# A change to a kernel

A Trainium2 kernel in raw Bass. Each change is traced through the code before it is run; then its result is given, and at the end why.

## The inputs

From the reference program:

~~~python
D_MODEL = 1024
BATCH = 1
SEQ = 256
DEPTH = 1
CHUNK = 128
N_SGU_GROUPS = 8
SGU_WIDTH = D_MODEL
SGU_GROUP_DIM = SGU_WIDTH // N_SGU_GROUPS
N_HEADS = 8
HEAD_DIM = 128
ATTN_WIDTH = N_HEADS * HEAD_DIM
Q_BLOCK = 128
D_FF = -(-8 * D_MODEL // (3 * 256)) * 256
EPS = 1e-6
_IN_SIZES = (SGU_WIDTH, SGU_WIDTH, ATTN_WIDTH, ATTN_WIDTH, ATTN_WIDTH, D_MODEL, D_MODEL, N_HEADS)
IN_WIDTH = sum(_IN_SIZES)
IN_SPLITS = tuple(int(s) for s in np.cumsum(_IN_SIZES)[:-1])
GRID_W = 64
N_MEM = 256
HEAD_DIM_2 = 64
MIX_WIDTH = D_MODEL
POOL_WIDTH = MIX_WIDTH // 4
POOL_WINDOWS = (2, 4, 8, 16)
POOL_GROUP = POOL_WIDTH // len(POOL_WINDOWS)
MLSTM_WIDTH = MIX_WIDTH // 4
MLSTM_HEADS = MLSTM_WIDTH // HEAD_DIM_2
MLSTM_CHUNK = 128
MLSTM_CONV = 5
ATTN_Q_WIDTH = MIX_WIDTH // 2
ATTN_Q_HEADS = ATTN_Q_WIDTH // HEAD_DIM_2
ATTN_KV_HEADS = ATTN_Q_HEADS // 4
ATTN_KV_WIDTH = ATTN_KV_HEADS * HEAD_DIM_2
ROPE_THETA = 10000.0
IN_COLS = sum(IN_SPLITS_2)
CA_HEADS = 4
N_EXPERTS = 16
def setup_inputs(seed=0):
    out = dict(first_inputs(seed))
    for name, value in second_inputs(seed + 1).items():
        if name != "x":
            out[name + "_2"] = value
    return out
def setup_inputs(seed=0):
    import zlib
    import numpy as np
    out = dict(_drawn_inputs(seed))
    spreads = {}
    factors = {'norm_mix_g_2': 2.904,
     'pool_scale_2': 4.181,
     'mlstm_norm_g_2': 6.765,
     'q_norm_g_2': 8.0,
     'k_norm_g_2': 8.0,
     'norm_mem_g_2': 8.0,
     'norm_ffn_g_2': 3.372}
    for name, (base, spread) in spreads.items():
        noise = np.random.default_rng([zlib.crc32(name.encode()), seed]).standard_normal(out[name].shape)
        drawn = base * np.exp(spread * noise) if base else spread * noise
        out[name] = jnp.asarray(drawn.astype(out[name].dtype))
    for name, factor in factors.items():
        out[name] = (out[name] * factor).astype(out[name].dtype)
    return out
~~~

## The kernel

This version passes the check below. Parts that the changes do not touch are left out, as marked.

~~~python
from contextlib import ExitStack
import concourse.bass as bass
from concourse import mybir
F32 = mybir.dt.float32
F32R = mybir.dt.float32r
U8 = mybir.dt.uint8
U32 = mybir.dt.uint32
ACT = mybir.ActivationFunctionType
ALU = mybir.AluOpType
AX = mybir.AxisListType
P = 128
T = 256
D = 1024
KD = 8
# ... lines 15 to 18 left out
EPS = 1e-6
NEG = -1e30
SC = P ** -0.5
U_VA, U_Q, U_K = (0, 2), (4, 8), (6, 10)
U_GB, U_VS, U_GA, U_U, U_OUT, U_CK = 12, 16, 20, 24, 28, 32
U_UP = tuple(34 + 6 * (f // 4) + f % 4 for f in range(16)) + tuple(range(58, 64))
U_DOWN = tuple(38 + 6 * (f // 4) + f % 4 // 2 for f in range(16)) + tuple(64 + i // 2 for i in range(6))
# ... lines 26 to 31 stand in the diff
              (2, 2), (4, 2), (11, 1), (20, 2), (6, 2), (0, 2))
class Signal:
    def __init__(self, sem):
        self.sem, self.count, self.value = sem, 0, {}
    def up(self, *names):
        self.count += 1
        for name in names:
            self.value[name] = self.count
        return self.sem, 1
    def at(self, *names):
        return self.sem, max(self.value.get(name, 0) for name in names)
    def so_far(self):
        return self.sem, self.count
class Count:
# ... lines 46 to 49 left out
    memset = affine_select = max = max_index = match_replace = dma_start = nop = op
# ... lines 51 to 58 left out
def build(nc, ctx, io, out):
# ... lines 60 to 66 left out
    def at(kb):
        return int((kb - 0.5) * 1024)
    def low(kb):
        return int(kb * 1024)
    X = place("X", [P, 2, D], F32, 0)
    CON = place("CON", [P, NCON], F32, low(8))
# ... lines 73 to 144 left out
    HS = place("HS", [P, 2, T], F32, at(190))
# ... lines 146 to 162 left out
    OTH = place("OTH", [P, 4, T], F32R, at(23))
    OTL = place("OTL", [P, 4, T], F32R, at(27))
# ... lines 165 to 170 left out
    AFF = place("AFF", [P, 2, 16], F32, low(10.5))
    COLS = place("COLS", [P, 2, 16], F32, low(10.625))
# ... lines 173 to 181 left out
    ORDER = place("ORDER", [P, 384], F32, at(17))
    CMP = place("CMP", [P, T], F32, at(18.5))
# ... lines 184 to 198 left out
    PB = [ctx.enter_context(nc.psum_tensor(f"PB{i}", [P, 512], F32)) for i in range(8)]
    ident = CON[:, 0:128]
# ... lines 201 to 209 left out
    cols = iter(range(256))
    def small(n=1):
        c = [next(cols) for _ in range(n)]
        return SM[:, c[0]:c[0] + n]
    prod, turn, mixd, moe = (Signal(sem(n)) for n in ("s_product", "s_turned", "s_mixed", "s_expert"))
    hi, act = Signal(sem("s_high")), Signal(sem("s_activated"))
    lo, vec = Signal(sem("s_low")), Signal(sem("s_formed"))
    lop, gps = Signal(sem("s_low_pool")), Signal(sem("s_pooled"))
# ... lines 218 to 232 left out
    halves = [slice(0, 512), slice(512, 1024)]
    tiles = [slice(0, P), slice(P, T)]
    wfv = WFR[:, 0:T].rearrange("p (k c) -> p k c", k=KD)
    gwv = [w[:, :].rearrange("p (k c) -> p k c", k=KD) for w in (GWH, GWL)]
    def row(name, n):
# ... lines 238 to 240 left out
    def half(i):
        return slice(64 * (i % 2), 64 * (i % 2) + 64)
    def raw_in(u):
        return s_w[u % NRAW], 16 * (u // NRAW + (u % NRAW > 1))
    def piece_at(p):
        u, c = p // 4, slice(512 * (p % 4), 512 * (p % 4) + 512)
        return RAW[u % NRAW][:, c], SPH[u % NSPLIT][:, c], SPL[u % NSPLIT][:, c]
    def with_gain(p):
        if p < 16:
            return [(slice(0, 512), GCOL[:, p % 8:p % 8 + 1])]
        if p < GAINED:
            return [(slice(256 * i, 256 * i + 256), GCOL[:, 2 * (p % 4) + i:2 * (p % 4) + i + 1]) for i in range(2)]
        if 4 * U_CQ <= p < 4 * U_CQ + 8:
            return [(slice(0, 512), GMEM[:, p - 4 * U_CQ:p - 4 * U_CQ + 1])]
        return []
    def unit_at(u, nk):
        return (SPH[u % NSPLIT][:, :].rearrange("p (k c) -> p k c", k=nk),
                SPL[u % NSPLIT][:, :].rearrange("p (k c) -> p k c", k=nk))
    ss = {n: [small(), small()] for n in ("x0", "x1", "po0", "po1", "pr0", "pr1", "fo0", "fo1", "mi0", "mi1", "me0", "me1", "ro0", "ro1")}
    rn = {n: small() for n in ss}
    first_act = small()
    fox_small = [[small(2) for _ in range(3)] for _ in range(8)]
    vsum = small(4)
    vn_small = [[small() for _ in range(3)] for _ in range(2)]
    rot_small = [[small(10), small(10)] for _ in range(2)]
    at_small = [[small(4), small(4)] for _ in range(4)]
    sv_small = [small(4) for _ in range(4)]
# ... lines 268 to 274 stand in the diff
        pair = io["wgu"][2 * e + g // 2] if g < 4 else io["wdn"][e]
        return pair[:, 4 * UNIT * (g % 2):4 * UNIT * (g % 2) + 4 * UNIT]
    def chunk_at(n):
        g, q = divmod(n, 4)
        return RING[SLOT_OF[g]][:, UNIT * q:UNIT * q + UNIT]
    def chunk_in(e, n, late=0):
# ... lines 281 to 293 left out
    def tensor(e):
# ... lines 295 to 300 left out
        def mm3(out_, lh, ll, rh, rl, first, final):
            e.matmul(out_, ll, rh, start=first, stop=False)
            e.matmul(out_, lh, rl, start=False, stop=False)
            return e.matmul(out_, lh, rh, start=False, stop=final)
        def wblock(u, s, bank, ah, al, *names):
            hv, lv = unit_at(u, KD)
            for k in range(KD):
                need_piece(4 * u + k // 2)
                c = slice(s * P, (s + 1) * P)
                i = mm3(PB[bank][:, 0:T], hv[:, k, c], lv[:, k, c], ah[:, k, :], al[:, k, :], k == 0, k == KD - 1)
            i.then_inc(*prod.up(*names, *([("unit", u)] if s == 1 else [])))
        def wide(u, s, bank, *names, rows=XT, high=XTH):
            hv, lv = unit_at(u, KD)
# ... lines 314 to 319 left out
            i.then_inc(*prod.up(*names, *([("unit", u)] if s == 1 else [])))
        def rk(u, k, xk, bank, ah, al, tile, first, final):
            need_piece(4 * u + k)
            hv, lv = unit_at(u, 4)
            x = tiles[tile]
            return mm3(PB[bank][:, :], ah[:, xk, x], al[:, xk, x], hv[:, k, :], lv[:, k, :], first, final)
        def rtile(u, bank, tile, input_at, name, ah=XTH, al=XTL, between=None):
            for j in range(2):
# ... lines 328 to 330 left out
                if j == 0:
                    if tile == 1:
                        i.then_inc(*prod.up(("unit", u)))
                    if between:
                        between()
            i.then_inc(*prod.up(name, *([("unit", u + 1)] if tile == 1 else [])))
        def turn_tile(src, tile, banks, waits, frees, name):
            for j in range(2):
                e.wait_ge(*waits[j])
                if frees:
                    e.wait_ge(*frees[j])
                for k in range(4 * j, 4 * j + 4):
                    i = e.transpose(PB[banks[j]][:, (k % 4) * P:(k % 4 + 1) * P], src[:, tile, k * P:(k + 1) * P], ident)
                i.then_inc(*turn.up((name, tile, j)))
        e.wait_ge(*gps.at("warm"))
        for _ in range(13):
# ... lines 347 to 353 left out
        for half_ in range(2):
            for j in range(2):
                for k, t in [(k, t) for k in range(4) for t in range(2)]:
# ... lines 357 to 359 left out
                    if k == 3 and (j or t):
                        i.then_inc(*prod.up(*([("va", half_, t)] if j else []), *([("unit", U_VA[half_] + j)] if t else [])))
# ... lines 362 to 378 left out
        def fox_turn(h):
# ... lines 380 to 384 left out
            i.then_inc(*turn.up(("fox", h)))
# ... lines 386 to 481 left out
        def ffn_down(f, t, *names):
            u, kk, x = U_DOWN[f], f % 2, tiles[t]
            hv, lv = unit_at(u, 4)
# ... lines 485 to 609 left out
        def memory_values(q):
            c, t = divmod(q, 2)
            u = U_CV + c
            hv, lv = unit_at(u, KD)
# ... lines 614 to 637 left out
        def out2(t, n, ks):
            for k in ks:
# ... lines 640 to 645 left out
                if k == 7:
                    i.then_inc(*prod.up(("out2", t, n), *([("unit", u)] if t else [])))
                elif k == 3 and t:
                    i.then_inc(*prod.up(("unit", u)))
# ... lines 650 to 660 left out
        for b in range(2):
            for t in range(2):
                i = e.transpose(PB[b][:, tiles[t]], HS[:, t, b * P:(b + 1) * P], ident)
            i.then_inc(*turn.up(("hs", b)))
# ... lines 665 to 668 left out
        turn_tile(X, 0, (0, 1), [vec.at(("add", 0, j)) for j in range(2)], [vec.at(("ct", 6 + j)) for j in range(2)], "cross")
        out2(1, 1, range(2, 8))
        QB, TB, SB = (4, 6), (5, 7), ((0, 1), (2, 3))
        def ca_turn_query(t):
# ... lines 673 to 676 left out
            i.then_inc(*turn.up(("ca_q", t)))
# ... lines 678 to 684 left out
        def ca_turn(t):
            for j in range(2):
# ... lines 687 to 691 left out
                i.then_inc(*turn.up(("ca_p", t, j)))
# ... lines 693 to 698 left out
        def ca_query(t, ks):
            for k in ks:
# ... lines 701 to 703 left out
                if k == 7:
                    i.then_inc(*prod.up(("ca_q", t), *([("unit", U_CQ + 1)] if t else [])))
                elif k == 3 and t:
                    i.then_inc(*prod.up(("unit", U_CQ)))
        def ca_out(t, n, ks):
            u = U_CO + n
            for k in ks:
                if n == k == 0:
                    e.wait_ge(*vec.at(("ca_o", t)))
                i = rk(u, k, k, SB[t][n], OTH, OTL, t, k == 0, k == 3)
                if k == 3:
                    i.then_inc(*prod.up(("ca_out", t, n), *([("unit", u)] if t else [])))
        e.wait_ge(*act.at(("attn_pt", 3, 0)))
        ca_query(0, range(4))
        turn_tile(X, 1, (2, 3), [vec.at(("add", 1, j)) for j in range(2)], [vec.at(("add", 0, n)) for n in range(2)], "cross")
# ... lines 719 to 729 left out
        ca_out(0, 0, range(4))
        ca_out(0, 1, (0,))
        ca_turn(1)
        ca_out(0, 1, (1,))
        ca_values(1)
        ca_out(0, 1, (2, 3))
        def keep_busy(b, n):
            for _ in range(n):
                e.matmul(PB[b][:, 0:P], ident, ident, start=True, stop=True)
        def router_parts(t):
            for k in range(KD):
                if k == 0:
                    e.wait_ge(*(vec.at(("ht", t))))
                elif k == 4:
                    e.wait_ge(*(act.at(("ht", t))))
                c = k % 4
                i = e.matmul(PB[4 + t][32 * c:32 * c + 32, 0:P], RWG[:, k, :], HT[:, k, tiles[t]], start=k < 4, stop=k >= 4)
            i.then_inc(*mixd.up(("parts", t)))
# ... lines 748 to 763 stand in the diff
                e.wait_ge(*vec.at(("res", 1, 0)))
# ... lines 765 to 771 stand in the diff
            else:
                e.wait_ge(*gps.at(("places", q)))
            if q > 1:
                e.wait_ge(*vec.at(("sel", q - 2)))
            e.matmul(PB[5 + 2 * (q % 2)][:, 0:P], ONER[:, :], BD[:, q, :, :].rearrange("p e c -> p (e c)"),
                     start=True, stop=True).then_inc(*mixd.up(("places", q)))
# ... lines 778 to 782 left out
        def gather_first(k):
# ... lines 784 to 786 left out
            for t in range(2):
                i = e.matmul(PB[b][:, 0:32], X[:, t, k * P:(k + 1) * P], SEL0[:, t, :], start=t == 0, stop=t == 1)
            i.then_inc(*moe.up(("first", k)))
        def gather(x):
            e.wait_ge(*(vec.at(("y", x - 2, 2)) if x > 1 else vec.at("cols")))
            for k in range(KD):
                for t in range(2):
                    i = e.matmul(PB[3][:, 32 * k:32 * k + 32], X[:, t, k * P:(k + 1) * P], SEL[:, t, 32 * x:32 * x + 32], start=t == 0, stop=t == 1)
            i.then_inc(*moe.up(("gather", x)))
        def expert_in(x, k):
            if x == 0:
                e.wait_ge(*act.at(("xs", 0, k)))
            elif k == 0:
                e.wait_ge(*vec.at(("xs", x)))
# ... lines 801 to 807 stand in the diff
                i.then_inc(*moe.up(("chunk", x, n)))
                if x == 0 and n == 0:
                    gather_first(1)
        def expert_hidden(x):
            if x == 15:
                e.wait_ge(*act.at(("gf", 1)))
                keep_busy(3, 5)
            e.wait_ge(*vec.at(("sgm", x)))
            e.wait_ge(*(vec.at("sel0") if x == 0 else act.at(("gf", 0)) if x == 15 else vec.at(("y", x - 1, 3))))
            for j in range(4):
                i = e.transpose(PB[2][:, j * P:(j + 1) * P], SG[:, j * P:(j + 1) * P], ident)
            i.then_inc(*turn.up(("sg", x)))
# ... lines 820 to 839 left out
        def combine(x, m):
            g, c = GT[x % 2], slice(T * (m % 2), T * (m % 2) + T)
# ... lines 842 to 868 left out
        i.then_inc(*moe.up("cols"))
        gather(1)
        for x in range(16):
            if x:
                expert_in(x, 0)
                combine(x - 1, 3)
                for k in range(1, KD):
# ... lines 876 to 878 left out
                    if x == 15:
                        if k == 5:
                            e.wait_ge(*gps.at("ones"))
                            e.wait_ge(s_gf, 16)
                            for i in range(2):
                                e.matmul(PB[2 + i][:, :], ONES[:, :], FROW[:, halves[i]], start=True, stop=True).then_inc(*moe.up(("gf", i)))
# ... lines 885 to 905 left out
    def scalar(e):
        done = [0]
        def high(n):
            for _ in range(n):
# ... lines 910 to 917 left out
                elif q == 0:
                    e.wait_ge(*raw_in(u))
                    if u >= NSPLIT:
                        e.wait_ge(*prod.at(("unit", u - NSPLIT)))
                if p == 4 * U_CQ:
                    e.wait_ge(s_gmem, 16)
                src, h, _ = piece_at(p)
# ... lines 925 to 1001 left out
        def joined(dst, bank, name, scale=1.0):
# ... lines 1003 to 1024 left out
        def fox_scores(h):
            i = h % 2
            nm, rs, _ = fox_small[h]
# ... lines 1028 to 1059 left out
        for h in range(2):
            high(8)
            for t in range(2):
                e.wait_ge(*prod.at(("vs", h, t)))
                e.activation(XN[:, t, halves[h]], PB[2 - 2 * h + t][:, :], ACT.Gelu_apprx_tanh,
                             accum_out=vsum[:, 2 * t + h:2 * t + h + 1]).then_inc(*act.up(("vs", t, h)))
        for t in range(2):
            nmu, ms, _ = vn_small[t]
# ... lines 1068 to 1218 left out
        def taps(b):
# ... lines 1220 to 1223 left out
            for j in range(1, 5):
                if b == 3:
                    e.wait_ge(*gps.at(("tap", 1, j)))
                e.activation(TAP[j - 1][:, :], CI[:, b, j:j + T], ACT.Copy, scale=CW[:, b, j:j + 1]).then_inc(*act.up(("tap", b, j)))
        def attn_scores(i):
            nm, rs = at_small[i]
            e.wait_ge(*vec.at(("attn_m", i)))
            if i > 1:
                e.wait_ge(*turn.at(("attn", i - 2, 1)))
            for j in range(2):
                for t in range(2):
                    n = 2 * j + t
                    e.activation(SP_[2 * (i % 2) + j][:, t * T:t * T + T], PB[2 + 2 * (i % 2) + j][:, t * T:t * T + T], ACT.Exp, scale=0.125,
                                 bias=nm[:, n:n + 1], accum_out=rs[:, n:n + 1]).then_inc(*act.up(("attn_e", i, n)))
# ... lines 1238 to 1242 left out
        def attn_turn(i):
            for j in range(2):
                e.wait_ge(*turn.at(("attn", i, j)))
# ... lines 1246 to 1253 left out
        for pr, bank in ((0, 1), (1, 0)):
# ... lines 1255 to 1260 left out
        for pr in range(2):
            e.activation(CTH[:, pr, :], PB[1][:, T * pr:T * pr + T], ACT.Copy, scale=PSC[:, pr:pr + 1]).then_inc(*act.up(("ct", pr)))
# ... lines 1263 to 1268 left out
        for b in (1, 3):
            e.wait_ge(*gps.at(("tap", b, 4)))
            e.activation(QK[:, b, :], CO[:, b, :], ACT.Tanh, scale=0.5).then_inc(*act.up(("qk", b)))
# ... lines 1272 to 1291 left out
        e.activation(HQ[:, :, :], HS[:, :, :], ACT.Square).then_inc(*act.up("hq"))
# ... lines 1293 to 1299 left out
        def cross_squares(t):
            for h in range(2):
# ... lines 1302 to 1304 left out
                e.activation(XJ[:, :], X[:, t, halves[h]], ACT.Square, scale=1.0 / 32, accum_out=ss[f"me{t}"][h]).then_inc(*act.up((f"me{t}", h)))
# ... lines 1306 to 1308 left out
        for j in range(2):
            high_turned(1, j, 2 + j, XQH, turn.at(("cross", 1, j)), "xq")
        high(2)
        QB, TB, SB = (4, 6), (5, 7), ((0, 1), (2, 3))
        def ca_query(t):
            e.wait_ge(*prod.at(("ca_q", t)))
            e.wait_ge(*gps.at(("r", f"me{t}")))
            e.activation(QR[:, :, tiles[t]], PB[QB[t]][:, :].rearrange("p (h c) -> p h c", h=4), ACT.Copy, scale=rn[f"me{t}"]).then_inc(*act.up(("ca_q", t)))
        def ca_turn_query(t):
            e.wait_ge(*turn.at(("ca_q", t)))
            e.activation(CQ[:, :, tiles[t]], PB[TB[t]][:, :].rearrange("p (h c) -> p h c", h=4), ACT.Copy).then_inc(*act.up(("ca_qt", t)))
        def ca_scores(t):
            nm, rs = ca_small[t]
            for j in range(2):
                e.wait_ge(*vec.at(("ca_m", t, j)))
                for h in (2 * j, 2 * j + 1):
                    e.activation(CP[:, 2 * h:2 * h + 2, tiles[t]], PB[SB[t][j]][:, (h % 2) * T:(h % 2) * T + T].rearrange("p (s c) -> p s c", s=2),
                                 ACT.Exp, scale=SC, bias=nm[:, h:h + 1], accum_out=rs[:, h:h + 1]).then_inc(*act.up(("ca_e", t, h)))
        def ca_turn(t):
            for j in range(2):
                e.wait_ge(*turn.at(("ca_p", t, j)))
                e.activation(CPT[:, t, 2 * j:2 * j + 2, :], PB[SB[t][j]][:, :].rearrange("p (h c) -> p h c", h=2), ACT.Copy).then_inc(*act.up(("ca_pt", t, j)))
        def ca_values(t):
            e.wait_ge(*mixd.at(("ca_v", t)))
            e.activation(OTH[:, :, tiles[t]], PB[QB[t]][:, :].rearrange("p (h c) -> p h c", h=4), ACT.Copy).then_inc(*act.up(("ca_o", t)))
# ... lines 1334 to 1337 left out
        ca_scores(0)
        ca_query(1)
        ca_turn(0)
        ca_turn_query(1)
        ca_values(0)
# ... lines 1343 to 1356 stand in the diff
            e.activation(LP[t][:, :], PB[4 + t][:, 0:P], ACT.Copy).then_inc(*act.up(("parts", t)))
# ... lines 1358 to 1370 stand in the diff
            e.activation(XS[0][:, k, :], PB[3 + 3 * (k % 2)][:, 0:32], ACT.Copy, scale=RG[:, k:k + 1]).then_inc(*act.up(("xs", 0, k)))
        def expert_hidden(x):
            e.wait_ge(*moe.at(("chunk", x, 15)))
            if x:
                e.wait_ge(*turn.at(("sg", x - 1)))
            e.activation(SG[:, :], PB[0][:, :], ACT.Silu).then_inc(*act.up(("sg", x)))
            e.wait_ge(*turn.at(("sg", x)))
# ... lines 1378 to 1380 left out
        def expert_out(x, m):
# ... lines 1382 to 1386 left out
            if (x, m) == (0, 0):
                e.wait_ge(*vec.at("cols"))
            e.activation(YH[m % 2][:, :], PB[3 - m % 2][:, 0:T], ACT.Copy, scale=COLS[:, 1, x:x + 1]).then_inc(*act.up(("y", x, m)))
# ... lines 1390 to 1394 left out
        for x in range(16):
# ... lines 1396 to 1398 left out
            if x == 15:
                e.wait_ge(*moe.at(("chunk", 15, 11)))
                for i in range(2):
                    e.wait_ge(*moe.at(("gf", i)))
                    e.activation(GF[:, halves[i]], PB[2 + i][:, :], ACT.Copy).then_inc(*act.up(("gf", i)))
# ... lines 1404 to 1406 left out
        def part_squares(t, m, at_, before):
            c = slice(0, 512) if m == 1 else slice(0, T)
            e.wait_ge(*at_)
            e.wait_ge(*before)
            e.activation(SG[:, c], PB[4 + 2 * t + m // 2][:, c], ACT.Square, scale=1.0 / 32, accum_out=MS3[:, t, m - 1:m]).then_inc(*act.up(("part", t, m)))
# ... lines 1412 to 1418 left out
        e.wait_ge(*act.at(("part", 1, 2)))
        e.activation(SG[:, 0:T], PB[0][:, T:2 * T], ACT.Square, scale=1.0 / 32, accum_out=MS3[:, 0, 2:3]).then_inc(*act.up(("part", 0, 3)))
        e.wait_ge(*gps.at("r_all"))
        e.activation(YG[:, 0, 0:512], YG[:, 0, 0:512], ACT.Copy, scale=r_all[:, 0:1]).then_inc(*act.up("out"))
        e.wait_ge(*act.at("out"))
        e.dma_start(out[0:P, 0:512], YG[:, 0, 0:512]).then_inc(s_out, 16)
    def vector(e):
# ... lines 1426 to 1440 left out
        def low_turned(t, j, bank, h, l, name):
            ps = PB[bank][:, :].rearrange("p (k c) -> p k c", k=4)
            e.wait_ge(*act.at((name, t, j)))
            e.tensor_tensor(l[:, 4 * j:4 * j + 4, tiles[t]], ps, h[:, 4 * j:4 * j + 4, tiles[t]].bitcast(F32), ALU.subtract).then_inc(*vec.up((name, t, j)))
        def mean_square(name, *at_):
            m = ss[name]
            for a in at_:
                e.wait_ge(*a)
            e.scalar_tensor_tensor(out=m[0], in0=m[0], scalar=EPS, in1=m[1], op0=ALU.add, op1=ALU.add).then_inc(*vec.up(("ms", name)))
        def prenorm(t, name, g, gain_value, out_name):
# ... lines 1451 to 1454 left out
            for h in range(2):
                c = halves[h]
                e.scalar_tensor_tensor(out=XN[:, t, c], in0=X[:, t, c], scalar=rn[name], in1=G[g][:, c], op0=ALU.mult, op1=ALU.mult).then_inc(*vec.up((out_name, t, h)))
        def postnorm(t, name, g, gain_value, out_name):
            if t == 0:
                e.wait_ge(s_g[g], gain_value)
            for h in range(2):
                e.wait_ge(*act.at((name, h)))
                e.tensor_tensor(XN[:, t, halves[h]], PB[4 + 2 * t + h][:, :], G[g][:, halves[h]], ALU.mult).then_inc(*vec.up())
            mean_square(name)
            e.wait_ge(*gps.at(("r", name)))
            for h in range(2):
                c = halves[h]
                e.scalar_tensor_tensor(out=X[:, t, c], in0=XN[:, t, c], scalar=rn[name], in1=X[:, t, c], op0=ALU.mult, op1=ALU.add).then_inc(*vec.up((out_name, t, h)))
        def low_block(k):
            e.wait_ge(*act.at(("xr", k)))
            e.tensor_tensor(XRL[:, k, :].rearrange("p (t c) -> p t c", t=2), XR[:, k // 2, :, k % 2, :],
                            XRH[:, k, :].rearrange("p (t c) -> p t c", t=2).bitcast(F32), ALU.subtract).then_inc(*vec.up(("xr", k)))
        def low_pair(pr):
            e.wait_ge(*act.at(("xr", 2 * pr)))
            e.tensor_tensor(XRL[:, 2 * pr:2 * pr + 2, :].rearrange("p k (t c) -> p k t c", t=2), XR[:, pr, :, :, :].rearrange("p t k c -> p k t c"),
                            XRH[:, 2 * pr:2 * pr + 2, :].rearrange("p k (t c) -> p k t c", t=2).bitcast(F32),
                            ALU.subtract).then_inc(*vec.up(("xr", 2 * pr), ("xr", 2 * pr + 1)))
# ... lines 1478 to 1503 left out
        def joined(dst, bank, name, scale=1.0):
# ... lines 1505 to 1523 left out
        def fox_scores(h):
            i, S = h % 2, PB[4 + h % 2]
            nm, rs, ri = fox_small[h]
# ... lines 1527 to 1573 left out
        for t in range(2):
            nmu, ms, r = vn_small[t]
# ... lines 1576 to 1635 left out
            e.tensor_tensor(g[:, :], g[:, :], PB[b0][:, 0:T], ALU.add).then_inc(*vec.up(("up", f, 0)))
            e.wait_ge(*act.at(("up", f, 1)))
            e.tensor_tensor(v[:, :], v[:, :], PB[b0 + 1][:, 0:T], ALU.add).then_inc(*vec.up(("up", f, 1)))
# ... lines 1639 to 1666 left out
        def rotary_squares(t):
            ms, _ = rot_small[t]
# ... lines 1669 to 1672 left out
        def rotary(t):
            _, r = rot_small[t]
# ... lines 1675 to 1733 left out
        def attn_scores(i):
            nm, _ = at_small[i]
# ... lines 1736 to 1740 left out
        def attn_norm(i):
            _, rs = at_small[i]
# ... lines 1743 to 1772 left out
        def scan_values(h):
# ... lines 1774 to 1781 left out
            e.wait_ge(*vec.so_far())
            e.tensor_tensor(rv, ov[:, :, :, 64], rv, ALU.max).then_inc(*vec.up())
            e.wait_ge(*vec.so_far())
            e.reciprocal(rd, rd).then_inc(*vec.up())
            e.wait_ge(*vec.so_far())
            e.tensor_tensor(HN[:, :, :], PB[1][:, 0:260].rearrange("p (c e) -> p c e", c=4)[:, :, 0:64],
                            rd.unsqueeze(2).to_broadcast([P, 4, 64]), ALU.mult).then_inc(*vec.up(("hn", h)))
            e.wait_ge(*vec.so_far())
# ... lines 1790 to 1795 left out
        for pr in range(2):
            e.scalar_tensor_tensor(out=CTL[:, pr, :], in0=PB[1][:, T * pr:T * pr + T], scalar=PSC[:, pr:pr + 1], in1=CTH[:, pr, :].bitcast(F32),
                                   op0=ALU.mult, op1=ALU.subtract).then_inc(*vec.up(("ct", pr)))
# ... lines 1799 to 1824 left out
        ms, r = hs_small
        hv = HS[:, :, :].rearrange("p t (h c) -> p (t h) c", c=64)
        e.wait_ge(*act.at("hq"))
        e.tensor_reduce(ms, HQ[:, :, :].rearrange("p t (h c) -> p (t h) c", c=64), AX.X, ALU.add).then_inc(*vec.up())
        e.wait_ge(*vec.so_far())
        e.tensor_scalar(ms, ms, 4.0 / 64, 4 * EPS, op0=ALU.mult, op1=ALU.add).then_inc(*vec.up("hs_ms"))
        low(4)
        e.wait_ge(*gps.at("hs"))
        e.tensor_tensor(hv, hv, r.unsqueeze(2).to_broadcast([P, 8, 64]), ALU.mult).then_inc(*vec.up())
        e.wait_ge(*vec.so_far())
# ... lines 1835 to 1839 left out
        def add_tile(t, bank, kind, name, ns=range(2)):
            for n in ns:
                e.wait_ge(*prod.at((kind, t, n)))
                e.tensor_tensor(X[:, t, halves[n]], X[:, t, halves[n]], PB[bank + n][:, :], ALU.add).then_inc(*vec.up((name, t, n)))
        add_tile(0, 2, "out2", "add")
# ... lines 1845 to 1847 left out
        add_tile(1, 6, "out2", "add")
        mean_square("me0", act.at(("me0", 1)))
# ... lines 1850 to 1853 left out
        mean_square("me1", act.at(("me1", 1)))
        QB, SB = (4, 6), ((0, 1), (2, 3))
        def ca_scores(t):
            nm, rs = ca_small[t]
            for j in range(2):
                c = nm[:, 2 * j:2 * j + 2]
                e.wait_ge(*mixd.at(("ca_s", t, j)))
                e.tensor_reduce(c, PB[SB[t][j]][:, :].rearrange("p (h s) -> p h s", h=2), AX.X, ALU.max).then_inc(*vec.up())
                e.wait_ge(*vec.so_far())
                e.tensor_scalar(c, c, -SC, None, op0=ALU.mult).then_inc(*vec.up(("ca_m", t, j)))
            for j in range(2):
                r = rs[:, 2 * j:2 * j + 2]
                e.wait_ge(*act.at(("ca_e", t, 2 * j + 1)))
                e.reciprocal(r, r).then_inc(*vec.up())
                e.wait_ge(*vec.so_far())
                for h in (2 * j, 2 * j + 1):
                    a = CP[:, 2 * h:2 * h + 2, tiles[t]]
                    e.tensor_scalar(a, a, rs[:, h:h + 1], None, op0=ALU.mult).then_inc(*vec.up(("ca_p", t, h)))
        def ca_values(t):
            e.wait_ge(*act.at(("ca_o", t)))
            e.tensor_tensor(OTL[:, :, tiles[t]], PB[QB[t]][:, :].rearrange("p (h c) -> p h c", h=4), OTH[:, :, tiles[t]].bitcast(F32), ALU.subtract).then_inc(*vec.up(("ca_o", t)))
        ca_scores(0)
        ca_values(0)
        ca_scores(1)
        add_tile(0, 0, "ca_out", "res", (0,))
        ca_values(1)
        add_tile(0, 0, "ca_out", "res", (1,))
# ... lines 1881 to 1921 stand in the diff
            w = e.tensor_scalar(SEL0[:, t, :], COUNT, rank[:, t:t + 1], rn[f"ro{t}"], op0=ALU.is_equal, op1=ALU.mult)
        w.then_inc(*vec.up("sel0"))
        tables = [PB[4][0:16, 0:T], AFT[0][:, :], AFT[1][:, :], AFT[0][:, :]]
        e.wait_ge(*turn.at(("aff", 1)))
        for q in range(4):
            s8 = slice(8 * q, 8 * q + 8)
# ... lines 1928 to 1930 left out
            e.wait_ge(*vec.so_far())
# ... lines 1932 to 1936 left out
        e.wait_ge(*vec.so_far())
        e.tensor_tensor(BD[:, 3, :, :], IDXF[:, s8].unsqueeze(1).to_broadcast([16, 16, 8]),
                        ident[0:16, 0:16].unsqueeze(2).to_broadcast([16, 16, 8]), ALU.mult).then_inc(*vec.up(("places", 3)))
        for q in range(4):
            place_of = PB[5 + 2 * (q % 2)][:, 0:P].rearrange("p (e c) -> p e c", e=16)
            e.wait_ge(*mixd.at(("places", q)))
            for t in range(2):
                dst = SEL[:, t, :].rearrange("p (e c) -> p e c", e=16)[:, :, 8 * q:8 * q + 8]
                w = e.tensor_scalar(dst, place_of, PIOTA[:, t:t + 1], rn[f"ro{t}"], op0=ALU.is_equal, op1=ALU.mult)
# ... lines 1946 to 1950 left out
        def expert_hidden(x):
            e.wait_ge(*act.at(("sg", x)))
            e.tensor_tensor(SG[:, :], SG[:, :], PB[1][:, :], ALU.mult).then_inc(*vec.up(("sgm", x)))
            if x == 0:
                e.wait_ge(s_iota, 32)
                e.wait_ge(*vec.at("cols"))
            if x > 1:
                e.wait_ge(*moe.at(("comb", x - 2, 3, 1)))
            e.tensor_scalar(GT[x % 2][:, :], IOTA[:, :], COLS[:, 0, x:x + 1], None, op0=ALU.is_equal).then_inc(*vec.up(("gt", x)))
        def expert_out(x, m):
            e.wait_ge(*act.at(("y", x, m)))
# ... lines 1962 to 1968 stand in the diff
                gather(x + 1)
            expert_hidden(x)
            for m in range(4):
                expert_out(x, m)
        e.wait_ge(*act.at(("gf", 1)))
# ... lines 1974 to 1979 left out
        def scaled(t, m):
            c = slice(0, 512) if m == 1 else slice(512, 768)
            if t == 0:
                e.wait_ge(*act.at(("part", t, m)))
# ... lines 1984 to 1994 left out
        e.wait_ge(*vec.so_far())
        e.tensor_tensor_reduce(XL[:, 1, 0:T], SQ[:, :], SQ[:, :], 1.0 / D, 0.0, ALU.mult, ALU.add, MS3[:, 1, 2:3]).then_inc(*vec.up())
        e.wait_ge(*act.at(("part", 0, 3)))
        e.wait_ge(*gps.at("eps"))
        e.wait_ge(*vec.so_far())
        e.tensor_reduce(total, MS3[:, :, :], AX.X, ALU.add).then_inc(*vec.up("total"))
# ... lines 2001 to 2003 left out
        e.wait_ge(*vec.so_far())
        for i, (t, h) in enumerate(((0, 1), (1, 1), (1, 0))):
            y = YG[:, t, halves[h]]
            e.tensor_scalar(y, y, r_all[:, t:t + 1], None, op0=ALU.mult).then_inc(*vec.up(("out", i)))
    def gpsimd(e):
        def power(out_, a, at_, *names):
            e.wait_ge(*at_)
            e.tensor_tensor(out_, a, MH[:, 0:a.shape[1]], ALU.pow).then_inc(*gps.up(*names))
        def norm_power(name):
            power(rn[name], ss[name][0], vec.at(("ms", name)), ("r", name))
        def low(*pieces):
            for p in pieces:
                src, h, l = piece_at(p)
                e.wait_ge(hi.sem, p + 1)
                e.tensor_tensor(l, src, h.bitcast(F32), ALU.subtract).then_inc(*lop.up())
# ... lines 2019 to 2032 left out
        e.affine_select(out=WT[:, :, :], in_=WT[:, :, :], compare_op=ALU.is_ge, fill=0.0, base=0, pattern=[[0, 8], [1, P]],
# ... lines 2034 to 2036 left out
        for name in ("po0", "pr0", "po1", "pr1", "fo0", "mi0"):
            norm_power(name)
        norm_power("fo1")
        norm_power("mi1")
# ... lines 2041 to 2052 left out
        def attn_norm(i):
            _, rs = at_small[i]
            e.wait_ge(*vec.at(("attn_r", i)))
            for n in range(4):
                a = SP_[2 * (i % 2) + n // 2][:, n % 2 * T:n % 2 * T + T]
                w = e.tensor_scalar(a, a, rs[:, n:n + 1], None, op0=ALU.mult)
# ... lines 2059 to 2061 left out
        attn_norm(1)
        attn_norm(2)
        power(hs_small[1], hs_small[0], vec.at("hs_ms"), "hs")
        norm_power("me0")
        norm_power("me1")
        e.wait_ge(*turn.at(("hs", 1)))
# ... lines 2068 to 2078 stand in the diff
            e.wait_ge(*vec.at(("index", q)))
            e.tensor_copy(IDXF[:, s8], IDXU[:, s8]).then_inc(*gps.up(("index", q)))
            e.wait_ge(*gps.at(("index", q)))
            e.tensor_tensor(BD[:, q, :, :], IDXF[:, s8].unsqueeze(1).to_broadcast([16, 16, 8]),
                            ident[0:16, 0:16].unsqueeze(2).to_broadcast([16, 16, 8]), ALU.mult).then_inc(*gps.up(("places", q)))
        e.wait_ge(*vec.at(("places", 3)))
# ... lines 2085 to 2089 left out
        e.memset(MS3[:, :, 3:4], EPS).then_inc(*gps.up("eps"))
        power(r_all, total, vec.at("total"), "r_all")
    def sync(e):
        for t in range(2):
            c = slice(512 * t, 512 * t + 512)
# ... lines 2095 to 2098 left out
        for i in range(2):
            c = slice(1024 * i, 1024 * i + 1024)
            e.dma_start(RAW[1][:, c], io["wst"][1][:, c]).then_inc(s_next[i], 16)
        e.dma_start(RAW[2][:, :], io["wst"][2]).then_inc(s_w[2], 16)
        for t in range(2):
            e.dma_start(X[:, t, :], io["x"][t * P:(t + 1) * P, :]).then_inc(s_x[t], 16)
# ... lines 2105 to 2112 left out
        def fill(first):
# ... lines 2114 to 2117 left out
        for u in range(3, NU):
            unit_split(u - NRAW)
            e.dma_start(RAW[u % NRAW][:, :], io["wst"][u]).then_inc(s_w[u % NRAW], 16)
            if u == NU - 5:
                e.wait_ge(*prod.at(("unit", U_CV + 1)))
# ... lines 2123 to 2125 left out
            elif u == NU - 4:
                e.wait_ge(*mixd.at(("scan_v", 3)))
                fill(14)
                e.wait_ge(*turn.at(("attn", 3, 1)))
# ... lines 2130 to 2133 left out
            elif u == NU - 2:
                e.wait_ge(*turn.at(("hs", 1)))
# ... lines 2136 to 2139 left out
        e.wait_ge(*prod.at(("unit", NU - 5)))
# ... lines 2141 to 2146 left out
        e.wait_ge(*prod.at(("unit", NU - 4)))
        fill(2)
        e.wait_ge(*prod.at(("unit", NU - 3)))
# ... lines 2150 to 2152 left out
        e.wait_ge(*prod.at(("unit", NU - 2)))
        fill(6)
        e.wait_ge(*prod.at(("unit", NU - 1)))
        fill(0)
        def part(x, g, q, n, s):
# ... lines 2158 to 2187 left out
        for i, (t, h) in enumerate(((0, 1), (1, 1), (1, 0))):
            e.wait_ge(*vec.at(("out", i)))
            e.dma_start(out[t * P:(t + 1) * P, halves[h]], YG[:, t, halves[h]]).then_inc(s_out, 16)
# ... lines 2191 to 2202 left out
def lay_out(inputs):
# ... lines 2204 to 2241 left out
    def gu_chunk(j):
        cols = [m[:, P * f:P * f + P] for f in (2 * j, 2 * j + 1) for m in (wg, wu)]
        return w_chunk(np.concatenate(cols, axis=1))
# ... lines 2245 to 2253 left out
    order = [h for b in range(4) for h in (b, 4 + b)]
# ... lines 2255 to 2271 left out
    one, zero, eye = np.ones((P, P), f32), np.zeros((P, P), f32), np.eye(P, dtype=f32)
# ... lines 2273 to 2338 left out
~~~

## The check

Each version is built for the chip and then run in the instruction-level simulator with its race detector on. The run must end, and the outputs must be finite and agree with the reference within bounds. A version can fail by a data race, a semaphore race, a deadlock, NaN or inf, wrong values, a read of memory that it has not written, or a refusal by the build. The simulator fills memory that was never written with NaN and refuses most reads of bytes that still belong to an earlier tile. The race detector takes semaphore waits and drains, with what follows from them, as order. Queue order serves between TensorE's matmuls and transposes, except in the row-tile case below; on another engine it does not order a compute instruction's write after an earlier compute instruction's read, whatever the distance. It also counts as data races, when nothing orders them, two engines on one PSUM bank and 32-partition quadrant, reads included; two matmuls from different row tiles of one tiling mode into one bank and quadrant; and two Pool instructions in which different Q7 cores both read or both write the same 16 partitions, the cores being counted from each operand's start partition. A wait on an engine's compute instruction covers its earlier compute instructions. Most reads of SBUF or PSUM bytes last written under another tensor's name are refused, padding included.

## Change 1, to the kernel above

~~~diff
--- before.py
+++ after.py
@@ -26,6 +26,7 @@
 U_AQ, U_AB, U_CONV, U_POOL, U_CV, U_OUT2, U_CQ, U_CO, NU = 67, 69, 71, 73, 75, 77, 81, 83, 85
 POOL_PIECES = ()
 GAINED = 24
+GROWN = 2.0 ** 64
 HIGH_FFN = (4, 4, 4, 4, 12, 4, 4, 4, 12, 4, 4, 4, 12, 5, 5, 5, 13, 5, 5, 5, 5, 5)
 SLOT_OF = (4, 5, 2, 3, 0, 1)
 FIRST_FILL = ((16, 2), (13, 1), (14, 1), (18, 1), (15, 1), (19, 1), (22, 2), (12, 1), (10, 1), (8, 1), (9, 1),
@@ -268,7 +269,7 @@
     hs_small = [small(8), small(8)]
     ca_small = [[small(4), small(4)] for _ in range(2)]
     af_small = [[small(), small()] for _ in range(2)]
-    rank_parts, rank = small(4), small(2)
+    rank, ss_last = small(2), small()
     MS3 = small(8).rearrange("p (t i) -> p t i", t=2)
     total, r_all = small(2), small(2)
     def weights_of(e, g):
@@ -748,16 +749,28 @@
         def router_logits(t):
             e.wait_ge(*act.at(("parts", t)))
             e.matmul(PB[4 + t][:, 0:16], LP[t][:, :], PICK, start=True, stop=True).then_inc(*mixd.up(("logits", t)))
+        def ca_out_last(n):
+            u, c = U_CO + 1, slice(T * n, T * n + T)
+            hv, lv = unit_at(u, 4)
+            for k in range(4):
+                i = mm3(PB[3][:, c], OTH[:, k, P:T], OTL[:, k, P:T], hv[:, k, c], lv[:, k, c], k == 0, k == 3)
+            i.then_inc(*prod.up(("ca_out", 1, 1 + n), *([("unit", u)] if n else [])))
+        def turn_last(part, blocks):
+            e.wait_ge(*vec.at(("res", 1, part)))
+            for k in blocks:
+                i = e.transpose(PB[6 + k // 4][:, (k % 4) * P:(k % 4 + 1) * P], X[:, 1, k * P:(k + 1) * P], ident)
+            i.then_inc(*turn.up(("route", 1, part)))
         ca_out(1, 0, range(4))
+        ca_out_last(0)
         turn_tile(X, 0, (4, 5), [vec.at(("res", 0, j)) for j in range(2)], None, "route")
-        ca_out(1, 1, range(2))
+        ca_out_last(1)
+        turn_last(0, range(4))
+        turn_last(1, (4, 5))
+        turn_last(2, (6, 7))
         e.wait_ge(*gps.at("rwg"))
         router_parts(0)
-        ca_out(1, 1, (2, 3))
+        router_parts(1)
         router_logits(0)
-        turn_tile(X, 1, (6, 7), [vec.at(("res", 1, j)) for j in range(2)], None, "route")
-        e.wait_ge(*act.at(("ht", 0)))
-        router_parts(1)
         router_logits(1)
         for t in range(2):
             if t == 0:
@@ -765,7 +778,7 @@
             e.wait_ge(*vec.at(("aff", t)))
             e.matmul(PB[2][:, tiles[t]], AFF[:, t, 0:1].to_broadcast([P, P]), ident, start=True, stop=True).then_inc(*mixd.up(("row", t)))
             e.transpose(PB[4][0:16, tiles[t]], AFF[:, t, :], ident).then_inc(*turn.up(("aff", t)))
-            keep_busy(7, 9 if t else 4)
+            keep_busy(7, 6 if t else 2)
         def places(q):
             if q == 3:
                 e.wait_ge(*vec.at(("places", q)))
@@ -801,7 +814,7 @@
             for b in range(2):
                 n = 2 * k + b
                 if k == 0:
-                    e.wait_ge(*(act.at(("sq", 1, b)) if x == 0 else vec.at(("sgm", x - 1)) if b else act.at(("sg", x - 1))))
+                    e.wait_ge(*(act.at(("sq", 1, 2 * b)) if x == 0 else vec.at(("sgm", x - 1)) if b else act.at(("sg", x - 1))))
                 need_chunk(chunk_in(x, n))
                 for c in range(4):
                     i = e.matmul(PB[b][32 * c:32 * c + 32, :], XS[x % 2][:, k, :], chunk_at(n)[:, 512 * c:512 * c + 512], start=k == 0, stop=k == KD - 1)
@@ -1343,14 +1356,15 @@
         ca_scores(1)
         ca_turn(1)
         ca_values(1)
-        def squares(t):
-            for h in range(2):
-                e.wait_ge(*vec.at(("res", t, h)))
-                if t:
-                    e.wait_ge(*act.at(("sq", 0, h)))
-                e.activation(PB[h][:, :], X[:, t, halves[h]], ACT.Square, scale=1.0 / 32, accum_out=ss[f"ro{t}"][h]).then_inc(*act.up(("sq", t, h)))
+        def squares(t, h):
+            e.wait_ge(*vec.at(("res", t, h)))
+            if t:
+                e.wait_ge(*act.at(("sq", 0, min(h, 1))))
+            c = halves[h] if t == 0 or h == 0 else slice(256 * h + 256, 256 * h + 512)
+            bank = PB[0][:, :] if h == 0 else PB[1][:, 0:c.stop - c.start] if h == 1 else PB[1][:, T:512]
+            e.activation(bank, X[:, t, c], ACT.Square, scale=1.0 / 32, accum_out=ss_last if h == 2 else ss[f"ro{t}"][h]).then_inc(*act.up(("sq", t, h)))
         def router_turned(t):
-            e.wait_ge(*turn.at(("route", t, 1)))
+            e.wait_ge(*turn.at(("route", t, 1 + t)))
             e.activation(HT[:, 4:8, tiles[t]], PB[5 + 2 * t][:, :].rearrange("p (k c) -> p k c", k=4), ACT.Copy).then_inc(*act.up(("ht", t)))
         def router_parts(t):
             e.wait_ge(*mixd.at(("parts", t)))
@@ -1358,13 +1372,16 @@
         def affinities(t):
             e.wait_ge(*vec.at(("aff_m", t)))
             e.activation(AFF[:, t, :], PB[4 + t][:, 0:16], ACT.Exp, bias=af_small[t][0], scale=rn[f"ro{t}"], accum_out=af_small[t][1]).then_inc(*act.up(("aff", t)))
-        squares(0)
+        for h in range(2):
+            squares(0, h)
+        squares(1, 0)
         router_turned(0)
+        squares(1, 1)
+        squares(1, 2)
+        router_turned(1)
         router_parts(0)
-        squares(1)
-        router_turned(1)
+        router_parts(1)
         affinities(0)
-        router_parts(1)
         affinities(1)
         def gather_first(k):
             e.wait_ge(*moe.at(("first", k)))
@@ -1881,41 +1898,40 @@
         def router_turned(t):
             e.wait_ge(*turn.at(("route", t, 0)))
             e.tensor_copy(HT[:, 0:4, tiles[t]], PB[4 + 2 * t][:, :].rearrange("p (k c) -> p k c", k=4)).then_inc(*vec.up(("ht", t)))
-        def counted(t, n, how, among, part_):
-            e.scalar_tensor_tensor(out=CMP[:, 0:n], in0=PB[2][:, 0:n], scalar=AFF[:, t, 0:1], in1=among, op0=how, op1=ALU.mult,
-                                   accum_out=rank_parts[:, part_:part_ + 1]).then_inc(*vec.up())
-        def affinities(t):
-            nmx, rs = af_small[t]
+        def counted(t):
+            e.scalar_tensor_tensor(out=CMP[:, :], in0=PB[2][:, 0:T], scalar=AFF[:, t, 0:1], in1=ORDER[:, P - P * t:384 - P * t],
+                                   op0=ALU.subtract, op1=ALU.is_gt, accum_out=rank[:, t:t + 1]).then_inc(*vec.up())
+        def logit_max(t):
+            nmx, _ = af_small[t]
             e.wait_ge(*mixd.at(("logits", t)))
             e.tensor_reduce(nmx, PB[4 + t][:, 0:16], AX.X, ALU.max).then_inc(*vec.up())
             e.wait_ge(*gps.at(("r", f"ro{t}")))
             e.wait_ge(*vec.so_far())
             e.tensor_scalar(nmx, nmx, rn[f"ro{t}"], -1.0, op0=ALU.mult, op1=ALU.mult).then_inc(*vec.up(("aff_m", t)))
-            if t:
-                e.wait_ge(*mixd.at(("row", 0)))
-                e.wait_ge(*gps.at("order"))
-                counted(0, P, ALU.is_equal, ORDER[:, 256:384], 1)
+        def affinities(t):
+            _, rs = af_small[t]
             e.wait_ge(*act.at(("aff", t)))
             e.reciprocal(rs, rs).then_inc(*vec.up())
             e.wait_ge(*vec.so_far())
-            e.tensor_scalar(AFF[:, t, :], AFF[:, t, :], rs, None, op0=ALU.mult).then_inc(*vec.up(("aff", t)))
+            e.tensor_scalar(AFF[:, t, :], AFF[:, t, :], rs, GROWN, op0=ALU.mult, op1=ALU.mult).then_inc(*vec.up(("aff", t)))
+        mean_square("ro0", act.at(("sq", 0, 1)))
+        add_tile(1, 2, "ca_out", "res", (0,))
         router_turned(0)
-        mean_square("ro0", act.at(("sq", 0, 1)))
-        add_tile(1, 2, "ca_out", "res")
+        e.wait_ge(*prod.at(("ca_out", 1, 1)))
+        e.tensor_tensor(X[:, 1, 512:768], X[:, 1, 512:768], PB[3][:, 0:T], ALU.add).then_inc(*vec.up(("res", 1, 1)))
+        mean_square("ro1", act.at(("sq", 1, 1)))
+        e.wait_ge(*prod.at(("ca_out", 1, 2)))
+        e.tensor_tensor(X[:, 1, 768:1024], X[:, 1, 768:1024], PB[3][:, T:512], ALU.add).then_inc(*vec.up(("res", 1, 2)))
         router_turned(1)
-        mean_square("ro1", act.at(("sq", 1, 1)))
+        logit_max(0)
+        logit_max(1)
         affinities(0)
         affinities(1)
         e.wait_ge(*mixd.at(("row", 1)))
+        e.wait_ge(*gps.at("order"))
+        counted(0)
         e.wait_ge(*vec.so_far())
-        counted(0, T, ALU.is_gt, ORDER[:, 0:256], 0)
-        e.wait_ge(*vec.so_far())
-        counted(1, T, ALU.is_gt, ORDER[:, 0:256], 2)
-        e.wait_ge(*vec.so_far())
-        counted(1, T, ALU.is_equal, ORDER[:, 128:384], 3)
-        parts = rank_parts.rearrange("p (t w) -> p t w", t=2)
-        e.wait_ge(*vec.so_far())
-        e.tensor_tensor(rank, parts[:, :, 0], parts[:, :, 1], ALU.add).then_inc(*vec.up())
+        counted(1)
         e.wait_ge(s_iota, 16)
         e.wait_ge(*vec.so_far())
         for t in range(2):
@@ -1962,7 +1978,8 @@
             e.scalar_tensor_tensor(out=YL[m % 2][:, :], in0=PB[3 - m % 2][:, 0:T], scalar=COLS[:, 1, x:x + 1], in1=YH[m % 2][:, :].bitcast(F32),
                                    op0=ALU.mult, op1=ALU.subtract).then_inc(*vec.up(("y", x, m)))
         e.wait_ge(*moe.at("cols"))
-        e.tensor_copy(COLS[:, :, :], PB[3][:, 0:32].rearrange("p (j e) -> p j e", j=2)).then_inc(*vec.up("cols"))
+        e.tensor_copy(COLS[:, 0, :], PB[3][:, 0:16])
+        e.tensor_scalar(COLS[:, 1, :], PB[3][:, 16:32], 1.0 / GROWN, None, op0=ALU.mult).then_inc(*vec.up("cols"))
         gather(1)
         for x in range(15):
             if x:
@@ -2068,11 +2085,14 @@
         e.memset(RWG[:, :, 16:32], 0.0)
         e.tensor_tensor(RWG[:, :, 0:16], RW[:, :, :], RG[:, :].unsqueeze(2).to_broadcast([P, KD, 16]), ALU.mult).then_inc(*gps.up("rwg"))
         norm_power("ro0")
-        norm_power("ro1")
+        e.wait_ge(*act.at(("sq", 1, 2)))
+        e.wait_ge(*vec.at(("ms", "ro1")))
+        e.tensor_scalar(rn["ro1"], ss_last, ss["ro1"][0], -0.5, op0=ALU.add, op1=ALU.pow).then_inc(*gps.up(("r", "ro1")))
         e.wait_ge(*mixd.at(("parts", 1)))
-        e.memset(ORDER[:, :], 1.0).then_inc(*gps.up("ones_order"))
+        e.memset(ORDER[:, 0:256], -1.0 / GROWN)
+        e.memset(ORDER[:, 256:384], 0.0).then_inc(*gps.up("ones_order"))
         e.wait_ge(*gps.at("ones_order"))
-        e.affine_select(out=ORDER[:, 256:384], in_=ORDER[:, 256:384], compare_op=ALU.is_ge, fill=0.0, base=-1, pattern=[[-1, P]],
+        e.affine_select(out=ORDER[:, 128:256], in_=ORDER[:, 128:256], compare_op=ALU.is_ge, fill=0.0, base=-1, pattern=[[-1, P]],
                         channel_multiplier=1).then_inc(*gps.up("order"))
         for q in range(3):
             s8 = slice(8 * q, 8 * q + 8)
~~~

### Trace

1. The diff in order.
- New constant `GROWN = 2.0 ** 64`.
- The small columns `rank_parts`(4) and `rank`(2) become `rank`(2) and `ss_last`(1), within `SM`.
- Tensor: `ca_out(1, 1, ...)` is split into `ca_out_last(0)` and `ca_out_last(1)`, the two 256-column halves of PB[3]. The tile-1 turn becomes three `turn_last` calls into PB[6] and PB[7]. `router_parts(1)` moves ahead of `router_logits(0)`, and the `keep_busy` counts shrink.
- Tensor `expert_in`: the wait for x == 0 at k == 0 becomes `("sq", 1, 2 * b)`.
- Scalar: `squares(t, h)` gains a third part for tile 1. It uses PB[0], PB[1] and `ss_last`. The turned copies and parts are reordered.
- Vector: `counted` compares differences with `ORDER`, `logit_max` is separated from `affinities`, AFF is scaled by GROWN, the residual of tile 1 is added in parts 0, 1 and 2, and COLS is written by two instructions.
- Pool: `r` of ro1 comes from `tensor_scalar` with add and pow, and ORDER is filled with -1/GROWN and 0.

2. Small columns. Six become three, so the iterator of 256 cannot run out here. `ss_last` is first written by Scalar's `squares(1, 2)` through `accum_out`. Pool reads it after `e.wait_ge(*act.at(("sq", 1, 2)))`. That closes it.

3. Operands of `ca_out_last`. `unit_at(84, 4)` gives [P, 4, 512], and c is 0:256 for n=0 and 256:512 for n=1. Are the pieces of unit 84 waited for, since `need_piece` is absent? `ca_out(0, 1, ...)` went through `rk` with u = U_CO + 1 for k = 0..3, each calling `need_piece(4 * u + k)` on the same engine. OTH and OTL of tile 1 are covered by `e.wait_ge(*vec.at(("ca_o", t)))` in `ca_out(1, 0, ...)`. The inputs are ordered. The unit signal comes at n = 1, after the last read of the unit.

4. Accumulation in PB[3]. Group n=0 runs k = 0..3 to its end before group n=1 starts. By the Trainium skill's PSUM page a start clears written-bits over the whole bank but leaves data, so the finished half keeps its sums. The values are right.

5. Who reads PB[3] while the second half is written? Tensor issues, in order:
`ca_out(1, 0, range(4))` into PB[2];
`ca_out_last(0)` into PB[3][:, 0:256], signalling `("ca_out", 1, 1)`;
`turn_tile(X, 0, (4, 5), ...)`, waiting on `("res", 0, 0)` and `("res", 0, 1)`;
`ca_out_last(1)` into PB[3][:, 256:512], with no wait inside;
`turn_last(0, range(4))`, waiting on `("res", 1, 0)`;
`turn_last(1, (4, 5))`, waiting on `("res", 1, 1)`.
Vector issues: mean square of ro0, then `add_tile(1, 2, "ca_out", "res", (0,))` giving `("res", 1, 0)` from PB[2], then `router_turned(0)`, then
`e.wait_ge(*prod.at(("ca_out", 1, 1)))` and
`e.tensor_tensor(X[:, 1, 512:768], X[:, 1, 512:768], PB[3][:, 0:T], ALU.add)`, which signals `("res", 1, 1)`.

6. Does anything put that Vector read after `ca_out_last(1)`? Its product wait is met by the count at the end of `ca_out_last(0)`; the second half raises the next count, which of Vector's waits only the later `("ca_out", 1, 2)` requires. `router_turned(0)` waits on `("route", 0, 0)`, raised inside `turn_tile(X, 0)`, again before `ca_out_last(1)`. The mean square waits on `("sq", 0, 1)`, which follows only `("res", 0, 1)`. None of these reaches the second half.

7. Does anything put `ca_out_last(1)` after the Vector read? That would need Tensor to wait on `("res", 1, 1)` or later, directly or through another engine. The last Vector waits before it are the two `("res", 0, j)` values, both raised before Vector comes to tile 1. The first wait on `("res", 1, 1)` stands in `turn_last(1, ...)`, after the matmuls. Neither direction is ordered.

8. The columns are disjoint, 0:256 against 256:512. Both lie in one 2 KiB bank and all four quadrants: an output of 128 rows at f32 columns 0..511 is bank 3 entire. The skill's PSUM page says a TensorE write and a VectorE read in one bank and quadrant collide even at disjoint columns, and the check counts this as a data race. The former code had one `ca_out(1, 1)` group, complete before its reader was released, so the hazard is new.

9. Banks 4 to 7. `router_parts(1)` writes PB[5], which Scalar read for `("ht", 0)`; `router_parts(0)` waited on that at k == 4. PB[6] was last read for `("ca_o", 1)`, waited on by `ca_out(1, 0)`. Vector reads PB[6] after `("route", 1, 0)`, and the later `turn_last` calls write PB[7]. Scalar reads PB[7] after `("route", 1, 2)`. These close.

10. Squares. h = 1 and h = 2 of tile 1 write PB[1][:, 0:256] and PB[1][:, 256:512] on one engine, and `expert_in` waits `("sq", 1, 2)` before bank 1. X columns are 512:768 and 768:1024 for h = 1 and 2, matching the `res` parts. Closed.

11. Deadlock? Scalar: `squares(1, 0)` needs `("res", 1, 0)`, which needs `("sq", 0, 1)`, already issued. Vector's ro1 mean square needs `("sq", 1, 1)`, after `router_turned(0)` on Scalar, which needs `("route", 0, 1)` only. No cycle in the printed lines.

12. Ranks. For t = 0 the slice is ORDER[:, 128:384], for t = 1 ORDER[:, 0:256]. The select keeps -2^-64 where p - c - 1 >= 0, otherwise 0. A difference greater than -2^-64 admits equality, and greater than 0 is strict, so earlier tokens win ties. The scaled affinities have steps of at least 2^-64 once they exceed 2^-40, that is for affinities above 2^-104. The gate is restored by `1.0 / GROWN` in COLS. The lines forming the table maxima are left out in part; a power of two does not alter their order.

13. COLS and ORDER. The unsignalled `tensor_copy` to COLS[:, 0, :] precedes the signalled `tensor_scalar`, and a wait on that covers it. The first ORDER memset is covered by `"ones_order"` likewise; both memsets start at partition 0, so each core keeps its own partitions. CMP is rewritten after `vec.so_far()`. Nothing fails here.

14. Weighing. The printed waits give no order between the second-half matmuls into PB[3] and Vector's read of the first half, on any schedule, while values, waits and operands elsewhere hold. The forecast is a data race by PSUM bank conflict on bank 3.

Verdict before the run: it fails with a data race (chance of passing: 6 in 100).

### Result

The version was refused by the build.

~~~text
AssertionError: tensor_scalar on nc.gpsimd: op0=add and op1=pow must each be one of bypass, add, subtract, mult, max, min, is_equal, is_gt, is_ge, is_le, is_lt, the Pool engine's TENSOR_SCALAR op set (neuron-cc: NCC_IXCG966 "Instruction engine check failed (Pool)"; a bit-vector op pair is a Vector-engine-only form there, NCC_IBIR766). not_equal and the bit-vector ops run on nc.vector.tensor_scalar; divide, pow, mod and abs_max on neither engine's tensor_scalar
  line 2356, in kernel: program(nc, io, out.rearrange("a t d -> (a t) d"))
  line 59, in program: build(nc, ctx, io, out)
  line 2221, in build: register(engine_program)
  line 2090, in gpsimd: e.tensor_scalar(rn["ro1"], ss_last, ss["ro1"][0], -0.5, op0=ALU.add, op1=ALU.pow).then_inc(*gps.up(("r", "ro1")))
~~~

## Trying a fix

The build refuses `op0=ALU.add, op1=ALU.pow` at line 2090: Pool's `tensor_scalar` set has add but no pow, and the message names neither engine's `tensor_scalar` as taking pow. Change 1 set this off by replacing `norm_power("ro1")` with one fused instruction. A repair must supply `(ss_last + ss["ro1"][0]) ** -0.5` in permitted forms. `power` already raises through Pool's `tensor_tensor` with `MH`, so a Pool add and then `power` keep the last sum off Vector; the second must wait on the first. No other printed `tensor_scalar` uses pow. Behind the refusal stands the hazard of trace steps 5 to 8 in PB[3]: the second group must wait for `("res", 1, 1)`. Moving `turn_last(0, range(4))` ahead keeps both halves and lets that turn overlap Vector.

~~~diff
--- before.py
+++ after.py
@@ -764,6 +764,7 @@
         ca_out_last(0)
         turn_tile(X, 0, (4, 5), [vec.at(("res", 0, j)) for j in range(2)], None, "route")
+        turn_last(0, range(4))
+        e.wait_ge(*vec.at(("res", 1, 1)))
         ca_out_last(1)
-        turn_last(0, range(4))
         turn_last(1, (4, 5))
         turn_last(2, (6, 7))
@@ -2088,5 +2089,6 @@
         e.wait_ge(*act.at(("sq", 1, 2)))
         e.wait_ge(*vec.at(("ms", "ro1")))
-        e.tensor_scalar(rn["ro1"], ss_last, ss["ro1"][0], -0.5, op0=ALU.add, op1=ALU.pow).then_inc(*gps.up(("r", "ro1")))
+        e.tensor_tensor(ss_last, ss_last, ss["ro1"][0], ALU.add).then_inc(*gps.up("ms_last"))
+        power(rn["ro1"], ss_last, gps.at("ms_last"), ("r", "ro1"))
         e.wait_ge(*mixd.at(("parts", 1)))
         e.memset(ORDER[:, 0:256], -1.0 / GROWN)
~~~

Both Pool instructions now use `tensor_tensor`, with add and pow, and the own-semaphore wait orders them. Vector's `("res", 1, 1)` depends on the first PB[3] group and the tile-0 turn, both issued before the new Tensor wait, so no cycle appears. The turn moved ahead needs only `("res", 1, 0)` and writes PB[6]. The remaining risk is a fault in left-out lines: reuse of the space of `ORDER`, or AFF values grown by `GROWN`. A pass is more likely than not. Chance of passing: 80 in 100.

The patched version passed the check.

The run confirms that the patched version builds and passes; it was not run on a chip. The patch cures the refusal. The PB[3] wait was not tested alone, and it gives up the overlap of the second group with Vector's read of the first half. "the second group must wait for `("res", 1, 1)`" is too wide: with both halves in one bank Vector's read could instead wait for `("ca_out", 1, 2)`, and PB[0], after a wait on `("sq", 1, 0)`, is another place to mend.

## Why change 1 failed

The deciding rule comes from the message: both ALU ops of a Pool `tensor_scalar` have to be in that instruction's own set. No wait, value or schedule plays a part in it. Before the change `norm_power("ro1")` raised the sum through `power`, a `tensor_tensor` with `MH`, and so never met the rule.

On a chip. The build refuses this version, so no program exists and nothing reaches a chip.

The trace in hindsight. Step 1 named the line, "Pool: `r` of ro1 comes from `tensor_scalar` with add and pow", and no later step tested it. Step 2 closed only the count of small columns and the order of the write and the read of `ss_last`, not the op pair of the instruction that reads it; step 13 took ORDER and COLS and passed over the instruction beside them. That the op pair was legal on Pool was assumed. The printed `power` helper was the cue: it takes a whole `MH` operand to raise to a power through `tensor_tensor`, so the change was the first printed Pool `tensor_scalar` with `pow`, and a new op form on an engine needs its op set checked.

Step 14 ranked a run-time race first without settling whether the build would accept every new instruction. The race of steps 5 to 8 follows from the printed waits, but no version that built was run with it. The patched version removes it with the wait on `("res", 1, 1)` before `ca_out_last(1)`, so its pass does not show what the check would have reported there.

To carry over. When a change fuses steps into a Pool `tensor_scalar`, check each of its two ops against that instruction's own op set, since `pow` accepted by `tensor_tensor` on the same engine proves nothing for it. Settle such build checks before ranking any run-time race.
